# A change to a kernel

A Trainium2 kernel in raw Bass. Each change is traced through the code before it is run; then its result is given, and at the end why.

## The inputs

From the reference program:

~~~python
D_MODEL = 2048
BATCH = 1
SEQ = 256
DEPTH = 1
DEC_BATCH = 8
DEC_SEQ = 8
PAST_LEN = 2048
PAGE_SIZE = 128
MIX = D_MODEL
HEAD_DIM = 64
ATT_WIDTH = MIX // 2
N_HEADS = ATT_WIDTH // HEAD_DIM
SSM_WIDTH = MIX // 4
SSM_GROUP = 16
N_SSM_GROUPS = SSM_WIDTH // SSM_GROUP
SSM_STATE = 64
CONV_CH = MIX // 4
CONV_K = 3
ATT_PATTERNS = ((128, 1), (512, 4), (2048, 16))
ATT_SPAN = 128
ATT_BLOCK = 128
ATT_MAX_WINDOW = 2048
D_FF = -(-8 * D_MODEL // (3 * 256)) * 256
IN_COLS = 3 * ATT_WIDTH + SSM_WIDTH + 3 * CONV_CH
SPLITS = (ATT_WIDTH, 2 * ATT_WIDTH, 3 * ATT_WIDTH, 3 * ATT_WIDTH + SSM_WIDTH,
          3 * ATT_WIDTH + SSM_WIDTH + CONV_CH, 3 * ATT_WIDTH + SSM_WIDTH + 2 * CONV_CH)
DT_MIN = 0.001
DT_MAX = 0.1
RMS_EPS = 1e-6
NEG = -1e30
kernel_name = 'hymba_s5_shortconv_dilated_swa_step'
~~~

The reference program's inputs, by name, type and shape:

~~~text
x_prompt: float32 [1, 256, 2048]
x_sample: float32 [8, 8, 2048]
cache_kv: float32 [1, 8, 2048, 2, 16, 64]
state_conv: float32 [1, 8, 2, 512]
state_ssm_re: float32 [1, 8, 32, 64]
state_ssm_im: float32 [1, 8, 32, 64]
g_mix_norm: float32 [1, 2048]
w_in: float32 [1, 2048, 5120]
ssm_a_re: float32 [1, 32, 64]
ssm_a_im: float32 [1, 32, 64]
ssm_log_dt: float32 [1, 32]
ssm_b_re: float32 [1, 32, 64, 16]
ssm_b_im: float32 [1, 32, 64, 16]
ssm_c_re: float32 [1, 32, 16, 64]
ssm_c_im: float32 [1, 32, 16, 64]
ssm_d: float32 [1, 32, 16]
ssm_w_glu: float32 [1, 512, 512]
ssm_b_glu: float32 [1, 512]
conv_w: float32 [1, 3, 512]
g_out: float32 [1, 2048]
w_out: float32 [1, 2048, 2048]
g_ffn_norm: float32 [1, 2048]
w_gate: float32 [1, 2048, 5632]
w_up: float32 [1, 2048, 5632]
w_down: float32 [1, 5632, 2048]
g_final: float32 [2048]
~~~

## The kernel

This version passes the check below. Parts that the changes do not touch are left out, as marked.

~~~python
import math
from contextlib import ExitStack
import concourse.bass as bass
import numpy as np
from concourse import mybir
ALU = mybir.AluOpType
ACT = mybir.ActivationFunctionType
AX = mybir.AxisListType
F32 = mybir.dt.float32
F32R = mybir.dt.float32r
I32 = mybir.dt.int32
ds = bass.ds
P = 128
D_MODEL, SEQ, DEC_BATCH, DEC_SEQ, PAST_LEN = 2048, 256, 8, 8, 2048
NT = SEQ + DEC_BATCH * DEC_SEQ
# ... lines 16 to 28 left out
SCALE = HEAD_DIM ** -0.5
PATTERNS = ((128, 1), (512, 4), (2048, 16))
ZH, ZGB, ZGC, ZU, ZQ, ZK, ZV = 0, 4, 8, 12, 16, 24, 32
NF = 8
# ... lines 33 to 37 left out
KEYS = KEYS_OLD + 512
KEY_TILES = KEYS // P
KQ = KEYS // 4
KW = KQ + 32
KU = 2 * P
KN = KEYS // KU
KS = 4
K_PARTS = ((0, 3), (3, KN))
NP = len(K_PARTS)
# ... lines 47 to 49 left out
UNIT = 1024
# ... lines 51 to 60 left out
LATE_SLOTS = (57, 61)
LATE = len(LATE_SLOTS)
SCAN0, SCAN1, SCAN2, SCAN_END = 24, 36, 43, 65
PAIRED = 6
# ... lines 65 to 68 left out
TURN, VALUES, OUTPUT = 6, 7, 12
# ... lines 70 to 88 left out
        at = 8 * (DEC_BATCH - 1) - 32 * j
# ... lines 90 to 103 left out
V_MIX, V_OUT, V_FFN, V_FIN, V_D, V_GLU, V_CW = 0, 16, 32, 48, 64, 68, 72
V_ARE, V_AIM, V_DT = 84, 100, 116
V_END = 132
# ... lines 107 to 114 left out
        self.eng, self.sem, self.done, self.it, self.per = eng, sem, 0, None, 0
    def value(self):
        return self.done if self.it is None else self.it * self.per + self.done
    def __call__(self, ins, wait=True):
# ... lines 119 to 123 left out
        self.it, self.per, self.start = it, per, self.done
# ... lines 125 to 127 left out
        self.it = None
def build(nc, a, o):
    with ExitStack() as ctx:
        base = (nc.sbuf_base + 63) // 64 * 64
        def at(name, shape, dt=F32, offset=None):
# ... lines 133 to 136 left out
            def take(self, name, shape, dt=F32):
                t = at(name, shape, dt, self.pos)
                self.pos += (4 * int(np.prod(shape[1:])) + 31) // 32 * 32
                assert self.pos <= self.end, (name, self.pos, self.end)
                return t
        TILE = NT * 4
# ... lines 143 to 145 left out
        END = H0 + 112640
        ZEND = H0 + ZT * TILE
        assert base + END <= nc.sbuf_usable_end
        keep = Region(0, X0)
        ident = keep.take("ident", [P, P])
        ones = keep.take("ones", [P, P])
        vec = keep.take("vec", [P, V_END])
# ... lines 153 to 159 left out
        rsum = keep.take("rsum", [P, DEC_BATCH])
# ... lines 161 to 168 left out
        xs = scan_place.take("xs", [P, 2, NT])
# ... lines 170 to 191 left out
        xs_odd = at("xs_odd", [P, 2, NT], F32, H0 + ZH * TILE)
        osb_late = at("osb_late", [P, LATE, 2 * P], F32, H0 + ZH * TILE)
# ... lines 194 to 198 left out
        ptk_late = [at("ptk_late0", [P, 4, 32], F32, H0 + ZH * TILE + 16 * P), powers_place.take("ptk_late1", [P, 4, 32])]
        ah = at("ah", [P, 2 * NC, NT], F32R, H0 + ZK * TILE)
        al = at("al", [P, 2 * NC, NT], F32R, H0 + ZV * TILE)
        upper = Region(ZEND, END)
        kv = upper.take("kv", [P, KV_ROOM])
        hb_more = upper.take("hb_more", [P, 2, NT])
        sall = upper.take("sall", [P, 4, KW])
        ptk = upper.take("ptk", [P, 4, KW])
        qst = upper.take("qst", [P, 2, NF, 32])
        mask = upper.take("mask", [P, KQ])
        mask_new = upper.take("mask_new", [P, NEW_W])
# ... lines 210 to 217 stand in the diff
        ho = upper.take("ho", [P, 2, ST, STEP1])
        wglu = at("wglu", [P, NC, SSM_WIDTH], F32, static)
        cu = at("cu", [P, NC, CL], F32, static)
# ... lines 221 to 225 left out
        params = Region(early.end, early.end + 16 * KW)
# ... lines 227 to 237 left out
        ps = ctx.enter_context(nc.psum_tensor("ps", [P, 8, 512], F32))
        names = """vec_in ident_in halo_in b_in mask_in pmask_in c_in h0_in glu_in
        state_stored k_stored v_stored conv_stored stored
        ones_set sq_ready sq_added sq_used pool_sq var_ready root_ready rstd_step rstd_ready m_hi m_lo
# ... lines 242 to 249 stand in the diff
        a_hi a_lo a_gain u_turned hb_pair
        conv_taps cu_ready conv_kept conv_done m_ready pool_step dve_step
# ... lines 252 to 254 left out
        S = {n: ctx.enter_context(nc.semaphore(n)) for n in names}
# ... lines 256 to 259 left out
        GEMMS = {"gu": (a["w_gu"], N_IN + N_OUT, D_FF // 512, U_IN, 2),
# ... lines 261 to 289 left out
        def scan_parts(s):
            return [(i, part) for i in range(ST) for part in range(5) if scan_slot(i, part) == s]
# ... lines 292 to 298 stand in the diff
            r, odd = divmod(s - PROMPT0, 2)
            return [r] if 0 <= r < NF and odd == step else []
        GLU0 = PROMPT0 + 5
        def turn_order(r):
            return (0, 1)
        def fills(s):
# ... lines 305 to 313 stand in the diff
                middle.append((5, ("glu", s - GLU0)))
            if s == SUM_SSM:
                middle.append((5, ("sum", 1)))
            if s == SUM_CONV:
                middle.append((5, ("sum", 2)))
            for b in batches(s, OUTPUT):
                if b >= LATE:
# ... lines 321 to 327 stand in the diff
                end.append((5, ("po", r)))
            for r in prompt_pair(s, 1):
                end += [(6, ("ppt", r, 0)), (7, ("ppt", r, 1)), (5, ("vs", r))]
# ... lines 331 to 342 stand in the diff
            here = [("k", b, NP * i + part) for i in range(KS) for b in batches(s, i) for part in range(NP)]
            here += [("v", b, j) for b in range(DEC_BATCH) for j in range(KEY_TILES) if value_slot(b, j) == s]
# ... lines 345 to 392 left out
        def _(sy):
            def unit(u):
                if raw_last(u) is not None:
                    sy.wait_ge(S["w_lo"], RAW + raw_last(u) + 1)
                if u >= RAW_TO and raw_place(u) == RAW - 1:
                    sy.wait_ge(S["v_used"], KEY_TILES * DEC_BATCH)
                sy.dma_start(raw[:, raw_place(u), :], weight(u)).then_inc(RAW_IN[raw_place(u)], 16)
            def load_kv(n):
# ... lines 401 to 403 left out
                for kind in ("k", "v"):
                    before = [m for m in range(KV_DONE[n] + 1) if KV_ORDER[m][0] == kind]
                    if before:
                        _, b, i = KV_ORDER[before[-1]]
                        if kind == "k":
                            sy.wait_ge(S["k_used"], KS * b + i // NP + 1)
                        else:
                            sy.wait_ge(S["v_used"], KEY_TILES * b + i + 1)
# ... lines 412 to 414 left out
                if kind == "k":
                    c0, c1 = K_PARTS[i % NP]
                    src = a["ck"][KN * b + c0:KN * b + c1, :, 512 * (i // NP):512 * (i // NP) + 512].rearrange("c p n -> p c n")
                    sy.dma_start(kv_place(n).rearrange("p (c n) -> p c n", n=512), src).then_inc(KV_IN[n % KV], 16)
                else:
                    sy.dma_start(kv_place(n), a["cv"][KEY_TILES * b + i, :, :]).then_inc(KV_IN[n % KV], 16)
            def load_x(c):
                sy.dma_start(x1[:, 4 * c:4 * c + 4, :], a["xt"][:, 4 * c:4 * c + 4, :]).then_inc(S[f"x_back{c}"], 16)
            def at_slot(s):
                if s == 4:
                    sy.dma_start(ident[:], a["consts"][:, 0:P]).then_inc(S["ident_in"], 16)
                    sy.dma_start(halo[:, :, 2:], a["halo"]).then_inc(S["halo_in"], 16)
                    sy.dma_start(bmat[:], a["ssm_b"]).then_inc(S["b_in"], 16)
                if s == 8:
                    sy.dma_start(cmat[:], a["ssm_c"]).then_inc(S["c_in"], 16)
                    sy.dma_start(h0[:], a["state"]).then_inc(S["h0_in"], 16)
                    sy.dma_start(mask[:], a["consts"][:, C_PAST:C_NEW]).then_inc(S["mask_in"], 16)
                    sy.dma_start(mask_new[:], a["consts"][:, C_NEW:C_PROMPT]).then_inc(S["mask_in"], 16)
                if s == 15:
                    sy.wait_ge(S["z_done"], 4)
                    for h in range(2):
                        sy.dma_start(zr[64 * h:64 * h + 64], z[64 - 64 * h:128 - 64 * h, ZU:ZU + NC, :]).then_inc(S["u_turned"], 16)
                if s == PROMPT0 + 4:
                    sy.wait_ge(S["z_done"], 20)
                    sy.dma_start(o["kv"][:, 0:NF, :], z[:, ZK:ZV, :]).then_inc(S["k_stored"], 16)
                if s == PROMPT0 + 8:
                    sy.wait_ge(S["z_done"], 28)
                    sy.dma_start(o["kv"][:, NF:2 * NF, :], z[:, ZV:ZT, :]).then_inc(S["v_stored"], 16)
# ... lines 443 to 466 left out
            sy.dma_start(vec[:], a["vecs"]).then_inc(S["vec_in"], 16)
            sy.dma_start(x1[:, 0, :], a["xt"][:, 0, :]).then_inc(S["x_tile"], 16)
            half = slice(UNIT // 2, UNIT)
            sy.dma_start(raw[:, 0, half], weight(0)[:, half]).then_inc(RAW_IN[0], 16)
            sy.dma_start(x1[:, 1, :], a["xt"][:, 1, :]).then_inc(S["x_in0"], 16)
            for j in range(1, U_IN):
                sy.dma_start(x1[:, 2 * j:2 * j + 2, :], a["xt"][:, 2 * j:2 * j + 2, :]).then_inc(S[f"x_in{j}"], 16)
                if j == 1:
                    for kk in range(2):
                        half = slice(512 * kk, 512 * kk + 512)
                        sy.dma_start(raw[:, 1, half], weight(1)[:, half]).then_inc((S["half_next"], RAW_IN[1])[kk], 16)
# ... lines 478 to 487 left out
            def weights(which):
                src, first, pairs, units, _ = GEMMS[which]
# ... lines 490 to 507 left out
        def _(act):
# ... lines 509 to 515 left out
            def gained_high(first, c, n=4):
                for i in range(n * c, n * c + n):
                    act.activation(xh[:, i, :], x1[:, i, :], ACT.Copy, scale=vec[:, first + i:first + i + 1]).then_inc(S["m_hi"], 1)
# ... lines 519 to 521 left out
            def high(u):
                act.wait_ge(RAW_IN[raw_place(u)], 16 * raw_count(u))
                act.wait_ge(S["unit_done"], u + 1)
                act.activation(whi[:, u % SPL, :], raw[:, raw_place(u), :], ACT.Copy).then_inc(S["w_hi"], 1)
# ... lines 526 to 532 left out
            def decays(i):
                if i:
                    act.wait_ge(S["x_scan"], i)
                act.activation(dec[:], keep_m[:], ACT.Copy, scale=decay[:, i:i + 1]).then_inc(S["dec_ready"], 1)
            def mixed_high(first, tile):
                for c in range(NC):
                    act.wait_ge(S["m_ready"], (0 if first == ZU else NC) + c + 1)
                    act.activation(xh[:, tile + c, :], z[:, first + c, :], ACT.Copy).then_inc(S["m_hi"], 1)
            def queries(b):
                if b >= 2:
                    act.wait_ge(S["k_used"], KS * (b - 1))
                if b == 0:
                    act.wait_ge(S["q_zero"], 1)
                    act.wait_ge(S["z_done"], 12)
                for e in range(2):
                    h = slice(64 * e, 64 * e + 64)
                    for i in range(2):
                        act.activation(qst[h, b % 2, i:NF:2, 16 * i + 8 * e:16 * i + 8 * e + 8],
                                       z[h, ZQ + i:ZQ + NF:2, SEQ + 8 * b:SEQ + 8 * b + 8], ACT.Copy).then_inc(S["q_ready"], 1)
            def spread_maxima(b):
                act.wait_ge(S["s_max"], b + 1)
                for j in range(4):
                    act.activation(quads[0:32, j, :], smax[32 * j:32 * j + 32, 0:4], ACT.Copy).then_inc(S["s_spread"], 1)
            def spread_bias(b):
# ... lines 557 to 576 stand in the diff
                        act.activation(z[64 * e:64 * e + 64, ZQ + i:ZQ + NF:2, SEQ + 8 * b:SEQ + 8 * b + 8],
                                       src[:, :, 16 * i + 8 * e:16 * i + 8 * e + 8], ACT.Copy).then_inc(S["o_moved"], 1)
            def prompt_exponents(r):
                act.wait_ge(S["ps_max"], r + 1)
                for e in range(2):
                    for t, (lo, hi) in enumerate(((0, P), (P, 3 * P))):
                        n = 2 * e + t
                        act.activation(sp[:, e, lo:hi], sp[:, e, lo:hi], ACT.Exp, bias=pmax[:, 1, n:n + 1],
                                       scale=SCALE, accum_out=pmax[:, 2, n:n + 1]).then_inc(S["pp_exp"], 1)
            def prompt_probabilities(r):
                for n, e in enumerate(turn_order(r)):
# ... lines 588 to 590 left out
                    act.activation(ptp[:, e], ps[:, 6 + e, 0:3 * P], ACT.Copy).then_inc(S["ppt_moved"], 1)
            def att_high(i):
# ... lines 593 to 597 left out
                act.activation(ah[:, i, 0:SEQ], z[:, ZQ + i, 0:SEQ], ACT.Copy, scale=vec[:, gain:gain + 1]).then_inc(S["a_hi"], 1)
            half = slice(0, UNIT // 2)
            act.dma_start(raw[:, 0, half], weight(0)[:, half]).then_inc(S["half_in"], 16)
            act.wait_ge(S["vec_in"], 16)
            act.activation(rtmp[:, 0:1], vec[:, 0:1], ACT.Copy)
            for u in range(2):
# ... lines 604 to 606 left out
                for kk in range(2):
                    half = slice(512 * kk, 512 * kk + 512)
                    if u == 0 and kk == 1:
                        act.wait_ge(S["x_in0"], 16)
                        act.wait_ge(S["x_first"], 1)
                        act.activation(xh[:, 1, :], x1[:, 1, :], ACT.Copy, scale=vec[:, V_MIX + 1:V_MIX + 2]).then_inc(S["m_hi"], 2)
                    act.wait_ge((S[("half_in", "half_next")[u]], RAW_IN[u])[kk], 16)
                    act.activation(whi[:, u, half], raw[:, u, half], ACT.Copy).then_inc(S[("hi_first", "w_hi")[kk]], 1)
            x_high(2)
            for s in range(SLOTS):
# ... lines 617 to 619 left out
                if s == GLU0 - 1:
                    act.wait_ge(S["y_acc"], NC)
                    for c in range(NC):
                        act.activation(z[:, ZU + c, :], z[:, ZU + c, :], ACT.Gelu_apprx_tanh).then_inc(S["y_glu"], 1)
                if GLU0 <= s < GLU0 + NC:
                    c = s - GLU0
                    act.wait_ge(S["glu_done"], c + 1)
                    act.activation(ysig[:, c, :], ps[:, 5, 0:NT], ACT.Sigmoid, bias=vec[:, V_GLU + c:V_GLU + c + 1]) \
                        .then_inc(S["glu_sig"], 1)
                for r in prompt_pair(s, 0):
# ... lines 630 to 639 stand in the diff
                    act.wait_ge(S["unit_done"], SPL + N_IN - 2)
                    mixed_high(ZU, 8)
                if s == SCAN0 - 1:
# ... lines 643 to 654 left out
                if s == SUM_SSM - 1:
                    act.wait_ge(S["y_gated"], NC)
                    act.activation(sqs[:], z[:, ZU:ZU + NC, :], ACT.Square).then_inc(S["sq_ready"], 1)
# ... lines 658 to 662 left out
                if ATT0 <= s < ATT0 + 2 * NC:
                    att_high(s - ATT0)
                if s in (ATT0 + 3, ATT0 + 4):
# ... lines 666 to 674 stand in the diff
                for r in prompt_pair(s, 1):
                    prompt_probabilities(r)
                    act.wait_ge(S["vs_done"], r + 1)
                    act.activation(vs[:].rearrange("p a n -> p (a n)"), ps[:, 5, 0:2 * P], ACT.Copy).then_inc(S["vs_moved"], 1)
                if s == VN_SLOT:
# ... lines 680 to 686 stand in the diff
                if s == SAMPLE_SLOT:
                    act.wait_ge(S["o_moved"], 4 * DEC_BATCH)
                    act.activation(sqa[:, :, SEQ:NT], z[:, ZQ:ZQ + NF, SEQ:NT], ACT.Square).then_inc(S["sq_ready"], 1)
                if s == SAMPLE_SLOT + 1:
                    act.wait_ge(S["a_gain"], 1)
                    act.activation(ah[:, :, SEQ:NT], zg[:], ACT.Copy).then_inc(S["a_hi"], 1)
                for b in batches(s, -1):
                    queries(b)
                for b in batches(s, 4):
                    spread_maxima(b)
                    spread_bias(b)
# ... lines 698 to 703 stand in the diff
                    if i > 1 and scan_slot(i - 2, 4) + 1 == s:
                        sample_tables(i)
            def new_x(c):
# ... lines 707 to 717 left out
            def split(which, it, j):
# ... lines 719 to 721 left out
                act.activation(whi[:, j % SPL, :], raw[:, j % RAW, :], ACT.Copy).then_inc(S["w_hi"], 1)
# ... lines 723 to 725 left out
            def h_high(it):
                act.wait_ge(S["h_ready"], it + 1)
                act.activation(hh[:, ds(it * 4, 4), :], hm[:, ds(it * 4, 4), :], ACT.Copy).then_inc(S["h_hi"], 1)
# ... lines 729 to 749 left out
            def final_gain(tiles):
                for i in tiles:
                    gain = V_FIN + i
                    act.activation(yout[:, i, :], x1[:, i, :], ACT.Copy, scale=vec[:, gain:gain + 1]).then_inc(S["y_gain"], 1)
# ... lines 754 to 779 left out
            act.activation(rstd[:], ps[:, 4, 0:NT], ACT.Copy).then_inc(S["rstd_copied"], 1)
# ... lines 781 to 785 left out
        def _(dve):
# ... lines 787 to 792 left out
            def variance(bank, tiles, sums):
                dve.wait_ge(S["sq_used"], sums)
                v.tensor_scalar(var[:], ps[:, bank, 0:NT], 1.0 / (P * tiles), EPS, ALU.mult, ALU.add).then_inc(S["var_ready"], 1)
# ... lines 796 to 823 left out
            def evict(u, n):
# ... lines 825 to 829 left out
                bank = first_bank(group) + n
                if u < N_IN:
# ... lines 832 to 835 left out
                    v.tensor_tensor(z[:, 4 * BLOCKS[group] + n, :], ps[:, bank, 0:NT], rstd[:], ALU.mult).then_inc(S["z_done"], 1)
                else:
# ... lines 838 to 840 left out
                    v.tensor_tensor(x1[:, 4 * c + n, :], ps[:, bank, 0:NT], x1[:, 4 * c + n, :], ALU.add).then_inc(S["x_done"], 1)
            def mask_scores(b, i):
                if i == 0:
                    if b:
                        dve.wait_ge(S["p_turned"], b)
                    else:
# ... lines 847 to 853 stand in the diff
                own = slice(32 * (b // 4), 32 * (b // 4) + 32)
                at = 8 * (DEC_BATCH - 1 - b)
                valid = mask_new[own, at:at + 32].rearrange("p (a n) -> p a n", a=1).to_broadcast([32, 4, 32])
# ... lines 857 to 863 stand in the diff
                v.tensor_tensor(smax[own, 0:4], smax[own, 0:4], smax[own, 4:8], ALU.max).then_inc(S["s_max"], 1)
            def maxima(b):
                dve.wait_ge(S["s_spread"], 4 * b + 4)
                v.tensor_reduce(sbias[0:32, 4:8], quads[0:32].rearrange("p j g -> p g j"), AX.X, ALU.max).then_inc(S["s_top"], 1)
            def no_new(quadrants):
                for q in quadrants:
                    step(v.memset(sall[q, :, KQ:KW], NEG))
            def turn_probabilities(b):
                dve.wait_ge(S["p_exp"], 4 * b + 4)
                if b:
                    dve.wait_ge(S["v_used"], KEY_TILES * b)
                if b < LATE:
                    if b == 0:
                        dve.wait_ge(S["x_rot"], PAIRED)
                    step(v.transpose(ptk_late[b][:], sall[:, :, KQ:KW]), wait=False)
                v.transpose(ptk[:].rearrange("p a n -> p (a n)"), sall[:].rearrange("p a n -> p (a n)")).then_inc(S["p_turned"], 1)
                dve.wait_ge(S["p_turned"], b + 1)
# ... lines 881 to 895 stand in the diff
                    dve.wait_ge(S["x_rot"], i + 1)
                    step(v.tensor_tensor(tm[:, 0], tm[:, 0], tm[:, 3], ALU.add), wait=False)
# ... lines 898 to 923 left out
            def input_sums():
                dve.wait_ge(S["dve_step"], step.value())
                v.tensor_tensor(bmat[:, 0], btmp[:, 0], btmp[:, 1], ALU.subtract).then_inc(S["bt_ready"], 1)
                turned, re_, im_ = (x.rearrange("p (t h s) n -> p h t (s n)", h=2, s=2) for x in (bmat[:, 1], btmp[:, 2], btmp[:, 3]))
                for h in range(2):
# ... lines 929 to 935 stand in the diff
                    dve.wait_ge(S["pmask_in"], 16)
                    dve.wait_ge(S["state_done"], ST)
                else:
                    dve.wait_ge(S["ppt_done"], 2 * r)
                for e in range(2):
                    dve.wait_ge(S["ps_done"], 2 * r + e + 1)
                    for t, (lo, hi) in enumerate(((0, P), (P, 3 * P))):
                        n = 2 * e + t
                        v.tensor_tensor_reduce(out=sp[:, e, lo:hi], in0=ps[:, 6 + e, lo:hi], in1=pmask[:, lo:hi], scale=1.0, scalar=-3e38,
                                               op0=ALU.add, op1=ALU.max, accum_out=pmax[:, 0, n:n + 1]).then_inc(S["ps_masked"], 1)
# ... lines 946 to 971 left out
            for u in range(2):
                if u == 1:
                    gained_low(V_MIX, 0, 1, 2)
                for kk in range(2):
                    half = slice(512 * kk, 512 * kk + 512)
                    if u == 0 and kk == 0:
                        dve.wait_ge(S["x_tile"], 16)
                        v.tensor_scalar(xh[:, 0, :], x1[:, 0, :], vec[:, V_MIX:V_MIX + 1], None, ALU.mult).then_inc(S["x_first"], 1)
# ... lines 980 to 988 left out
            for s in range(SLOTS):
# ... lines 990 to 1033 left out
                if s == 2:
                    dve.wait_ge(S["den_ready"], 1)
                    v.reciprocal(par[:, 10, :], par[:, 10, :]).then_inc(S["den_turned"], 1)
# ... lines 1037 to 1039 left out
                if s == 12:
                    dve.wait_ge(S["c_in"], 16)
                    v.tensor_scalar(cmat[:, 1], cmat[:, 1], -1.0, None, ALU.mult).then_inc(S["c_ready"], 1)
# ... lines 1043 to 1046 left out
                if s == BT_SLOT:
                    for i in range(2):
                        dve.wait_ge(S["bt_done"], i + 1)
                        v.tensor_copy(bt[:, i].rearrange("p c n -> p (c n)"), ps[:, 6 + i, :]).then_inc(S["bt_moved"], 1)
                for n, (at, src) in enumerate(((SUM_SSM - 1, sqs), (SUM_CONV - 1, sqc))):
                    if s == at:
                        dve.wait_ge(S["sq_ready"], 5 + n)
                        step(v.tensor_tensor(src[:, 0:2], src[:, 2:4], src[:, 0:2], ALU.add))
                        v.tensor_tensor(src[:, 0], src[:, 1], src[:, 0], ALU.add).then_inc(S["sq_paired"], 1)
# ... lines 1056 to 1075 left out
                if s == SAMPLE_SLOT:
                    dve.wait_ge(S["o_moved"], 4 * DEC_BATCH)
                    gains = vec[:, V_OUT + 4:V_OUT + 4 + NF].rearrange("p (f n) -> p f n", n=1).to_broadcast([P, NF, NT - SEQ])
                    v.tensor_tensor(zg[:], z[:, ZQ:ZQ + NF, sample], gains, ALU.mult).then_inc(S["a_gain"], 1)
                if s == SAMPLE_SLOT + 2:
                    dve.wait_ge(S["a_hi"], NF + 1)
                    v.tensor_tensor(al[:, :, sample], zg[:], ah[:, :, sample].bitcast(F32), ALU.subtract).then_inc(S["a_lo"], 1)
                    dve.wait_ge(S["sq_ready"], 9)
                    att_sum(4, sample)
                    att_sum(2, sample)
# ... lines 1086 to 1102 stand in the diff
                        dve.wait_ge(S["glu_sig"], NC)
                        v.tensor_tensor(z[:, ZU + c, :], z[:, ZU + c, :], ysig[:, c, :], ALU.mult).then_inc(S["y_gated"], 1)
                if s == SUM_SSM:
                    scales_first(1, rstd_s)
                if s == SUM_SSM + 1:
                    scales_rest(1, rstd_s)
                    normed(ZU, V_OUT + 12, rstd_s)
# ... lines 1110 to 1237 left out
        def _(pool):
# ... lines 1239 to 1267 left out
            g_.memset(qst[:], 0.0).then_inc(S["q_zero"], 1)
            g_.memset(vn[:], 0.0).then_inc(S["vn_zero"], 1)
# ... lines 1270 to 1336 left out
            pool.wait_ge(S["q_zero"], 1)
# ... lines 1338 to 1388 left out
            def add_squares(src, chunks, ready):
# ... lines 1390 to 1393 left out
                g_.tensor_tensor(src[:, 0, :], src[:, 1, :], src[:, 0, :], ALU.add).then_inc(S["sq_added"], 1)
# ... lines 1395 to 1400 left out
        def _(pe):
            t_ = nc.tensor
            pe.sem_inc(S["unit_done"], SPL)
            def sums(src, tiles, bank):
                for n, i in enumerate(tiles):
                    last = t_.matmul(ps[:, bank, 0:NT], ones[:], src[:, i, :], start=(n == 0), stop=(n == len(tiles) - 1))
                last.then_inc(S["sq_used"], 1)
            def fill(bank, *key):
                name, value = BEFORE[bank, key]
                pe.wait_ge(S[name], value)
            def project(i):
                if i == 0:
# ... lines 1413 to 1445 stand in the diff
                    pe.wait_ge(KV_IN[n % KV], 16 * (n // KV + 1))
# ... lines 1447 to 1462 stand in the diff
                                     start=start, stop=stop, tile_position=(0, 32 * g))
                return last
            def values(b, j):
                if j == 0:
                    fill(4, "av", b)
                    pe.wait_ge(S["p_turned"], b + 1)
                if j == KEY_TILES - 1 and b >= LATE:
                    pe.wait_ge(S["vn_moved"], 2)
                    weigh(4, ptk[:, :, KQ:KW], vn, False, False)
# ... lines 1472 to 1481 stand in the diff
                for i in range(2):
                    last = t_.transpose(ps[:, bank, P * i:P * i + P], src[:, P * i:P * i + P], ident[:])
                last.then_inc(S["o_turned"], 1)
            def prompt_scores(r):
                for rows, keys in ((slice(0, P), slice(0, P)), (slice(P, SEQ), slice(0, SEQ))):
                    for e in range(2):
                        if rows.start == 0:
                            fill(6 + e, "ps", r, e)
                        h = slice(64 * e, 64 * e + 64)
                        last = t_.matmul(ps[:, 6 + e, rows.start:rows.start + keys.stop], z[h, ZQ + r, rows], z[h, ZK + r, keys], start=True, stop=True)
# ... lines 1492 to 1522 left out
            def middle(s):
# ... lines 1524 to 1535 left out
                if s == SUM_SSM:
                    fill(5, "sum", 1)
                    pe.wait_ge(S["sq_paired"], 1)
                    sums(sqs, [0], 5)
                if s == SUM_CONV:
                    fill(5, "sum", 2)
# ... lines 1542 to 1547 stand in the diff
                for b in range(DEC_BATCH):
# ... lines 1549 to 1557 stand in the diff
                    prompt_values(r)
                    turn_prompt(r)
                if s == BT_SLOT:
                    pe.wait_ge(S["bt_ready"], 3)
                    pe.wait_ge(S["ident_in"], 16)
                    for i in range(2):
                        fill(6 + i, "bt", i)
                        for c in range(NC):
                            last = t_.transpose(ps[:, 6 + i, P * c:P * c + P], bmat[:, i, 4 * c:4 * c + 4, :].rearrange("p s n -> p (s n)"), ident[:])
# ... lines 1567 to 1584 stand in the diff
            def inner_unit(u, j, b0):
                pe.wait_ge(S["w_hi"], u + 1)
                for src in (whi, wlo):
                    if src is wlo:
# ... lines 1589 to 1698 left out
            pe.wait_ge(S["o_moved"], 4 * DEC_BATCH)
# ... lines 1700 to 1829 left out
~~~

## The check

Each version is built for the chip and then run in the instruction-level simulator with its race detector on. The run must end, and the outputs must be finite and agree with the reference within bounds. A version can fail by a data race, a semaphore race, a deadlock, NaN or inf, wrong values, a read of memory that it has not written, or a refusal by the build. The simulator fills memory that was never written with NaN and refuses most reads of bytes that still belong to an earlier tile. The race detector takes semaphore waits and drains, with what follows from them, as order. Queue order serves between TensorE's matmuls and transposes, except in the row-tile case below; on another engine it does not order a compute instruction's write after an earlier compute instruction's read, whatever the distance. It also counts as data races, when nothing orders them, two engines on one PSUM bank and 32-partition quadrant, reads included; two matmuls from different row tiles of one tiling mode into one bank and quadrant; and two Pool instructions in which different Q7 cores both read or both write the same 16 partitions, the cores being counted from each operand's start partition. A wait on an engine's compute instruction covers its earlier compute instructions. Most reads of SBUF or PSUM bytes last written under another tensor's name are refused, padding included.

## Change 1, to the kernel above

~~~diff
--- before.py
+++ after.py
@@ -210,8 +210,9 @@
         vn = upper.take("vn", [P, ATT_WIDTH])
         osb = upper.take("osb", [P, 2 * P])
         quads = upper.take("quads", [P, 4, 4])
-        psums = upper.take("psums", [P, DEC_BATCH, 4])
-        fold = upper.take("fold", [P, 32])
+        psums = upper.take("psums", [P, 2, 4])
+        sums_at = upper.take("sums_at", [P, 4, 4])
+        sums_all = upper.take("sums_all", [P, 4])
         static = upper.pos
         bt = upper.take("bt", [P, 2, NC, P])
         cmat = upper.take("cmat", [P, 2, ST, 32])
@@ -242,8 +243,8 @@
         x_tile half_in half_next warmed hi_first lo_first cf_ready sq_joined sq_paired roots_ready rstd_spread rstd_copied
         w_hi w_lo unit_done bank_done z_done x_done free0 free1 x_att
         den_ready den_turned sin_ready sin_done bt_ready bt_done bt_moved c_ready early_done keep_ready
-        q_zero q_ready k_used s_masked s_max s_spread s_top s_bias p_exp p_turned new_masked fold_ready vn_zero
-        p_sums s_sum v_used vn_done vn_moved
+        q_zero q_ready k_used s_masked s_max s_spread s_top s_bias p_exp p_turned new_masked vn_zero
+        p_sums s_sum s_inv v_used vn_done vn_moved
         o_scaled o_turned o_moved late_done late_added
         vs_done vs_moved ps_done ps_masked ps_max pp_exp pp_norm ppt_done ppt_moved po_done po_moved
         tab_ready tab_copied dec_ready x_proj x_moved x_rot x_scan ssm_h c_done y_acc state_done y_glu glu_done glu_sig y_gated
@@ -292,7 +293,11 @@
         def projected(s):
             return [i for i in range(ST) if scan_slot(i - (i < PAIRED and i % 2), 0) == s]
         def state_bank(i):
-            return 4 if i < PAIRED and i % 2 else 6
+            if i >= PAIRED:
+                return slice(5, 7)
+            return slice(4, 6) if i % 2 else slice(6, 8)
+        def y_bank(it):
+            return 7 if it in (1, 2) else 5
         def batches(s, step):
             return [b for b in range(DEC_BATCH) if START_OF[b] + step == s]
         def prompt_pair(s, step):
@@ -305,9 +310,9 @@
             middle, end = [], []
             for i in range(ST):
                 if scan_slot(i, 4) + 2 == s and i % 4 == 3:
-                    middle.append((5, ("y", i // 4)))
+                    middle.append((y_bank(i // 4), ("y", i // 4)))
             for i in projected(s):
-                middle += [(state_bank(i), ("x", i)), (state_bank(i) + 1, ("x", i))]
+                middle += [(bank, ("x", i)) for bank in range(8)[state_bank(i)]]
             for r in prompt_pair(s, 0):
                 middle += [(6, ("ps", r, 0)), (7, ("ps", r, 1))]
             if GLU0 <= s < GLU0 + NC:
@@ -321,7 +326,7 @@
                     end.append((4, ("turn", b)))
             for step in range(KS):
                 for b in batches(s, step):
-                    end.append((6, ("score", b, step)))
+                    end.append((7, ("score", b, step)))
             for b in batches(s, VALUES):
                 end.append((4, ("av", b)))
             for r in prompt_pair(s - 2, 0):
@@ -331,12 +336,12 @@
             if s == BT_SLOT:
                 end += [(6, ("bt", 0)), (7, ("bt", 1))]
             if s == VN_SLOT:
-                end.append((7, ("vn", 0)))
+                end.append((6, ("vn", 0)))
             for b in range(LATE):
                 if s == LATE_SLOTS[b]:
-                    end.append((7, ("late", b)))
+                    end.append((6, ("late", b)))
                 if s == LATE_SLOTS[b] + 1:
-                    end.append((7, ("turn", b)))
+                    end.append((6, ("turn", b)))
             return middle, end
         KV_ORDER, KV_SLOT = [], []
         for s in range(SLOTS):
@@ -557,20 +562,30 @@
                 act.wait_ge(S["s_top"], b + 1)
                 for j in range(4):
                     act.activation(sbias[32 * j:32 * j + 32, 0:4], sbias[0:32, 4:8], ACT.Copy, scale=-SCALE).then_inc(S["s_bias"], 1)
+            def spread_sums(b):
+                act.wait_ge(S["p_exp"], 4 * b + 4)
+                if b:
+                    act.wait_ge(S["s_sum"], b)
+                for j in range(4):
+                    act.activation(sums_at[0:32, j, :], psums[32 * j:32 * j + 32, b % 2, :], ACT.Copy).then_inc(S["p_sums"], 1)
+            def deal_sums(b):
+                act.wait_ge(S["s_sum"], b + 1)
+                for g in range(4):
+                    act.activation(rsum[32 * g:32 * g + 32, b:b + 1], sums_all[0:32, g:g + 1], ACT.Copy).then_inc(S["s_inv"], 1)
             def exponent(b, groups):
                 act.wait_ge(S["s_bias"], 4 * b + 4)
                 for g in groups:
                     act.activation(sall[:, g, :], sall[:, g, :], ACT.Exp, bias=sbias[:, g:g + 1], scale=SCALE,
-                                   accum_out=psums[:, b, g:g + 1]).then_inc(S["p_exp"], 1)
+                                   accum_out=psums[:, b % 2, g:g + 1]).then_inc(S["p_exp"], 1)
             def scale_output(b):
                 act.wait_ge(S["v_used"], KEY_TILES * (b + 1))
-                act.wait_ge(S["s_sum"], b + 1)
+                act.wait_ge(S["s_inv"], 4 * b + 4)
                 if b > LATE:
                     act.wait_ge(S["o_turned"], TURNS.index(b - 1) + 1)
                 act.activation(osb_late[:, b, :] if b < LATE else osb[:], ps[:, 4, 0:2 * P], ACT.Copy, scale=rsum[:, b:b + 1]).then_inc(S["o_scaled"], 1)
             def move_output(b):
                 act.wait_ge(S["o_turned"], TURNS.index(b) + 1)
-                bank = 7 if b < LATE else 4
+                bank = 6 if b < LATE else 4
                 for e in range(2):
                     for i in range(2):
                         src = ps[64 * e:64 * e + 64, bank, P * i:P * i + P].rearrange("p (c n) -> p c n", n=32)
@@ -630,10 +645,9 @@
                     prompt_exponents(r)
                 for i in projected(s):
                     act.wait_ge(S["x_proj"], i + 1)
-                    bank = state_bank(i)
                     if i > 1:
                         act.wait_ge(S["x_rot"], i - 1 if i <= PAIRED else i)
-                    act.activation((xs if bank == 6 else xs_odd)[:], ps[:, bank:bank + 2, 0:NT], ACT.Copy).then_inc(S["x_moved"], 1)
+                    act.activation((xs_odd if i < PAIRED and i % 2 else xs)[:], ps[:, state_bank(i), 0:NT], ACT.Copy).then_inc(S["x_moved"], 1)
                 if s + 3 >= U_IN:
                     high(s + 2)
                 if s == N_IN - 2:
@@ -666,9 +680,10 @@
                     c = s - ATT0 - 3
                     act.activation(sqa[:, 4 * c:4 * c + 4, 0:SEQ], z[:, ZQ + 4 * c:ZQ + 4 * c + 4, 0:SEQ], ACT.Square).then_inc(S["sq_ready"], 1)
                 for b in batches(s, OUTPUT):
-                    scale_output(b)
                     if b >= LATE:
                         move_output(b)
+                for b in batches(s, VALUES + 4):
+                    scale_output(b)
                 for r in prompt_pair(s - 2, 0):
                     act.wait_ge(S["po_done"], r + 1)
                     act.activation(z[:, ZQ + r, 0:SEQ], ps[:, 5, 0:SEQ], ACT.Copy).then_inc(S["po_moved"], 1)
@@ -680,7 +695,7 @@
                     act.wait_ge(S["vn_done"], 1)
                     act.wait_ge(S["vn_zero"], 1)
                     for e in range(2):
-                        act.activation(vn[0:64, 512 * e:512 * e + 512], ps[64 * e:64 * e + 64, 7, :], ACT.Copy).then_inc(S["vn_moved"], 1)
+                        act.activation(vn[0:64, 512 * e:512 * e + 512], ps[64 * e:64 * e + 64, 6, :], ACT.Copy).then_inc(S["vn_moved"], 1)
                 for b in range(LATE):
                     if s == LATE_SLOTS[b] + 1:
                         move_output(b)
@@ -698,6 +713,10 @@
                     exponent(b, (0, 1))
                 for b in batches(s, 5):
                     exponent(b, (2, 3))
+                for b in batches(s, VALUES):
+                    spread_sums(b)
+                for b in batches(s, VALUES + 2):
+                    deal_sums(b)
                 for i in range(ST):
                     if i and scan_slot(i - 1, 2) + 1 == s:
                         decays(i)
@@ -847,7 +866,7 @@
                         dve.wait_ge(S["mask_in"], 32)
                         dve.wait_ge(S["early_done"], 1)
                 dve.wait_ge(S["k_used"], KS * b + i + 1)
-                v.tensor_tensor_reduce(out=sall[:, i, 0:KQ], in0=ps[:, 6, 0:KQ], in1=mask[:], scale=1.0, scalar=-3e38,
+                v.tensor_tensor_reduce(out=sall[:, i, 0:KQ], in0=ps[:, 7, 0:KQ], in1=mask[:], scale=1.0, scalar=-3e38,
                                        op0=ALU.add, op1=ALU.max, accum_out=smax[:, i:i + 1]).then_inc(S["s_masked"], 1)
                 if i < KS - 1:
                     return
@@ -857,7 +876,7 @@
                 fresh = sall[own, :, KQ:KW]
                 if b:
                     dve.wait_ge(S["new_masked"], b)
-                v.tensor_tensor(fresh, ps[own, 6, KQ:KQ + P].rearrange("p (a n) -> p a n", n=32), valid, ALU.add).then_inc(S["new_masked"], 1)
+                v.tensor_tensor(fresh, ps[own, 7, KQ:KQ + P].rearrange("p (a n) -> p a n", n=32), valid, ALU.add).then_inc(S["new_masked"], 1)
                 dve.wait_ge(S["new_masked"], b + 1)
                 step(v.tensor_reduce(smax[own, 4:8], fresh, AX.X, ALU.max))
                 dve.wait_ge(S["s_masked"], KS * b + KS)
@@ -881,15 +900,18 @@
                 if b < DEC_BATCH - 1:
                     no_new((slice(32, 64), slice(64, P)) if b + 1 < 4 else (slice(0, 32), slice(64, P)))
             def inverse_sums(b):
-                dve.wait_ge(S["p_sums"], b + 1)
-                v.reciprocal(rsum[:, b:b + 1], ps[:, 4, 2 * P:2 * P + 1]).then_inc(S["s_sum"], 1)
+                dve.wait_ge(S["p_sums"], 4 * b + 4)
+                if b:
+                    dve.wait_ge(S["s_inv"], 4 * b)
+                step(v.tensor_reduce(sums_all[0:32], sums_at[0:32].rearrange("p j g -> p g j"), AX.X, ALU.add))
+                v.reciprocal(sums_all[0:32], sums_all[0:32]).then_inc(S["s_sum"], 1)
             def scan(i, part):
                 c_, s_ = (tab[:, i % 2, j:j + 1, :].to_broadcast([P, 2, NT]) for j in range(2))
                 if part == 0:
                     dve.wait_ge(S["tab_ready"], i + 1)
                     dve.wait_ge(S["tab_copied"], i + 1)
                     dve.wait_ge(S["x_moved"], i + 1)
-                    x = xs if state_bank(i) == 6 else xs_odd
+                    x = xs_odd if i < PAIRED and i % 2 else xs
                     step(v.tensor_tensor(tm[:, 0:2], x[:], c_, ALU.mult), wait=False)
                     v.tensor_tensor(tm[:, 2:4], x[:], s_, ALU.mult).then_inc(S["x_rot"], 1)
                 if part == 1:
@@ -929,7 +951,7 @@
                     v.tensor_tensor(turned[:, 1 - h], re_[:, h], im_[:, h], ALU.add).then_inc(S["bt_ready"], 1)
             def scan_output(it):
                 dve.wait_ge(S["c_done"], 4 * it + 4)
-                v.scalar_tensor_tensor(out=z[:, ZU + it, :], in0=z[:, ZU + it, :], scalar=vec[:, V_D + it:V_D + it + 1], in1=ps[:, 5, 0:NT],
+                v.scalar_tensor_tensor(out=z[:, ZU + it, :], in0=z[:, ZU + it, :], scalar=vec[:, V_D + it:V_D + it + 1], in1=ps[:, y_bank(it), 0:NT],
                                        op0=ALU.mult, op1=ALU.add).then_inc(S["y_acc"], 1)
             def prompt_masks(r):
                 if r == 0:
@@ -1086,17 +1108,15 @@
                     v.tensor_tensor(sqa[:, 0, sample], sqa[:, 1, sample], sqa[:, 0, sample], ALU.add).then_inc(S["sq_added"], 1)
                 if s == START_OF[0] - 3:
                     dve.wait_ge(S["early_done"], 1)
-                    dve.wait_ge(S["ident_in"], 16)
                     no_new((slice(32, 64), slice(64, P)))
-                    v.tensor_reduce(fold[:], ident[:].rearrange("p (j m) -> p m j", j=4), AX.X, ALU.add).then_inc(S["fold_ready"], 1)
                 for b in batches(s, 4):
                     maxima(b)
-                for b in batches(s, VALUES + 4):
+                for b in batches(s, VALUES + 1):
                     inverse_sums(b)
                 for b in range(LATE):
                     if s == LATE_SLOTS[b]:
                         dve.wait_ge(S["late_done"], b + 1)
-                        v.scalar_tensor_tensor(out=osb_late[:, b, :], in0=ps[:, 7, 0:2 * P], scalar=rsum[:, b:b + 1], in1=osb_late[:, b, :],
+                        v.scalar_tensor_tensor(out=osb_late[:, b, :], in0=ps[:, 6, 0:2 * P], scalar=rsum[:, b:b + 1], in1=osb_late[:, b, :],
                                                op0=ALU.mult, op1=ALU.add).then_inc(S["late_added"], 1)
                 if s == GLU0 + NC - 1:
                     for c in range(NC):
@@ -1413,33 +1433,34 @@
                     pe.wait_ge(S["bt_moved"], 2)
                     pe.wait_ge(S["u_turned"], 32)
                 for plane, src in enumerate((z[:, ZU:ZU + NC, :], zr)):
-                    fill(state_bank(i) + plane, "x", i)
+                    bank = range(8)[state_bank(i)][plane]
+                    fill(bank, "x", i)
                     row = 32 * ((i + 2 * plane) % 4)
                     q = slice(row, row + 32)
-                    last = t_.matmul(ps[:, state_bank(i) + plane, 0:NT], bt[q, plane, i // 4, :], src[q, i // 4, :], start=True, stop=True,
+                    last = t_.matmul(ps[:, bank, 0:NT], bt[q, plane, i // 4, :], src[q, i // 4, :], start=True, stop=True,
                                      tile_position=(row, 0))
                 last.then_inc(S["x_proj"], 1)
             def read_out(i):
                 pe.wait_ge(S["ssm_h"], i + 1)
                 if i == 3:
                     pe.wait_ge(S["c_ready"], 1)
-                fill(5, "y", i // 4)
+                fill(y_bank(i // 4), "y", i // 4)
                 for plane in range(2):
                     for j, h in zip(range(i - 3, i + 1), hbs):
                         q = slice(32 * (j % 4), 32 * (j % 4) + 32)
-                        last = t_.matmul(ps[q, 5, 0:NT], cmat[:, plane, j, :], h[:, plane], start=(plane == 0), stop=(plane == 1),
+                        last = t_.matmul(ps[q, y_bank(i // 4), 0:NT], cmat[:, plane, j, :], h[:, plane], start=(plane == 0), stop=(plane == 1),
                                          tile_position=(0, 32 * (j % 4)))
                 last.then_inc(S["c_done"], 4)
             def scores(b, i):
                 if i == 0:
                     pe.wait_ge(S["q_ready"], 4 * (b + 1))
-                fill(6, "score", b, i)
+                fill(7, "score", b, i)
                 if i == KS - 1:
                     pe.wait_ge(S["z_done"], 20)
                     q = slice(32 * (b // 4), 32 * (b // 4) + 32)
                     for f in range(NF):
                         at = KQ + 32 * (f // 2)
-                        t_.matmul(ps[q, 6, at:at + 32], qst[:, b % 2, f, :], z[:, ZK + f, SEQ + 32 * (b // 4):SEQ + 32 * (b // 4) + 32],
+                        t_.matmul(ps[q, 7, at:at + 32], qst[:, b % 2, f, :], z[:, ZK + f, SEQ + 32 * (b // 4):SEQ + 32 * (b // 4) + 32],
                                   start=(f % 2 == 0), stop=(f % 2 == 1), tile_position=(0, 32 * (b // 4)))
                 for part, (c0, c1) in enumerate(K_PARTS):
                     n = KV_AT["k", b, NP * i + part]
@@ -1447,16 +1468,9 @@
                     keys = kv_place(n).rearrange("p (c h t j n) -> p c h t j n", h=2, t=2, j=4, n=32)
                     for half in range(2):
                         for j in range(4):
-                            last = t_.matmul(ps[32 * j:32 * j + 32, 6, 64 * c0:64 * c1], qst[:, b % 2, 2 * i + half, :],
+                            last = t_.matmul(ps[32 * j:32 * j + 32, 7, 64 * c0:64 * c1], qst[:, b % 2, 2 * i + half, :],
                                              keys[:, :, half, :, j, :], start=(half == 0), stop=(half == 1), tile_position=(0, 32 * j))
                 last.then_inc(S["k_used"], 1)
-            def sum_probabilities(b):
-                pe.wait_ge(S["fold_ready"], 1)
-                pe.wait_ge(S["p_exp"], 4 * b + 4)
-                for g in range(4):
-                    last = t_.matmul(ps[32 * g:32 * g + 32, 4, 2 * P:2 * P + 1], fold[:], psums[:, b, g:g + 1], start=True, stop=True,
-                                     tile_position=(0, 32 * g))
-                last.then_inc(S["p_sums"], 1)
             def weigh(bank, turned, vals, start, stop):
                 for g in range(4):
                     last = t_.matmul(ps[32 * g:32 * g + 32, bank, 0:2 * P], turned[:, g, :], vals[:, 2 * P * g:2 * P * g + 2 * P],
@@ -1472,10 +1486,8 @@
                 n = KV_AT["v", b, j]
                 pe.wait_ge(KV_IN[n % KV], 16 * (n // KV + 1))
                 weigh(4, ptk[:, :, 32 * j:32 * j + 32], kv_place(n), j == 0, j == KEY_TILES - 1).then_inc(S["v_used"], 1)
-                if j == KEY_TILES - 1:
-                    sum_probabilities(b)
             def turn_output(b):
-                bank, src = (4, osb) if b >= LATE else (7, osb_late[:, b, :])
+                bank, src = (4, osb) if b >= LATE else (6, osb_late[:, b, :])
                 if b >= LATE:
                     pe.wait_ge(S["o_scaled"], b + 1)
                 fill(bank, "turn", b)
@@ -1542,6 +1554,9 @@
                     pe.wait_ge(S["sq_paired"], 2)
                     sums(sqc, [0], 5)
             def end(s):
+                for b in batches(s, OUTPUT):
+                    if b >= LATE:
+                        turn_output(b)
                 for step in range(KS):
                     for b in batches(s, step):
                         scores(b, step)
@@ -1549,9 +1564,6 @@
                     for j in range(KEY_TILES):
                         if value_slot(b, j) == s:
                             values(b, j)
-                for b in batches(s, OUTPUT):
-                    if b >= LATE:
-                        turn_output(b)
                 for r in prompt_pair(s - 2, 0):
                     prompt_output(r)
                 for r in prompt_pair(s, 1):
@@ -1567,18 +1579,18 @@
                         last.then_inc(S["bt_done"], 1)
                 if s == VN_SLOT:
                     pe.wait_ge(S["z_done"], 28)
-                    fill(7, "vn", 0)
+                    fill(6, "vn", 0)
                     for i in range(4):
                         for e in range(2):
-                            last = t_.matmul(ps[64 * e:64 * e + 64, 7, P * i:P * i + P], z[:, ZV + 4 * e + i, SEQ:NT], ident[:], start=True, stop=True,
+                            last = t_.matmul(ps[64 * e:64 * e + 64, 6, P * i:P * i + P], z[:, ZV + 4 * e + i, SEQ:NT], ident[:], start=True, stop=True,
                                              tile_position=(0, 64 * e))
                     last.then_inc(S["vn_done"], 1)
                 for b in range(LATE):
                     if s == LATE_SLOTS[b]:
-                        fill(7, "late", b)
+                        fill(6, "late", b)
                         pe.wait_ge(S["vn_moved"], 2)
                         pe.wait_ge(S["p_turned"], b + 1)
-                        weigh(7, ptk_late[b], vn, True, True).then_inc(S["late_done"], 1)
+                        weigh(6, ptk_late[b], vn, True, True).then_inc(S["late_done"], 1)
                     if s == LATE_SLOTS[b] + 1:
                         pe.wait_ge(S["late_added"], b + 1)
                         turn_output(b)
~~~

### Trace

**Step 1, hunks in order.**
- Buffers: `psums` shrinks to [P,2,4]; `fold` goes; `sums_at` [P,4,4] and `sums_all` [P,4] come.
- Semaphores: `fold_ready` goes, `s_inv` comes.
- `state_bank` returns a slice: i>=6 banks 5,6; odd i<6 banks 4,5; even i<6 banks 6,7. `y_bank`: 7 for it 1,2, else 5.
- `fills`: y and x by the new banks; score 6→7; vn, late and late turn 7→6.
- ACT: `spread_sums`, `deal_sums`; `exponent` uses `b % 2`; `scale_output` waits `s_inv` and moves to slot VALUES+4 = 11; move, x and vn banks altered.
- DVE: score reads from bank 7; `inverse_sums` reduces in SBUF at slot VALUES+1 = 8; `scan_output` and the late add change bank; the fold build goes.
- PE: banks altered, `sum_probabilities` removed, `turn_output` first in `end`.

**Step 2, arithmetic of the sums.** Old: `fold[p,m]` is 1 where p%32 = m, so partition 32g+m received the sum over j of `psums[32j+m, b, g]`. New: `sums_at[0:32, j, :]` takes `psums[32*j:32*j+32, b % 2, :]`, giving element [m,j,g]. The view `"p j g -> p g j"` reduced on X sums j into `sums_all[m,g]`. The reciprocal follows, and `rsum[32 * g:32 * g + 32, b:b + 1]` takes column g. The values agree. The shapes are [32,4], [32,4,4] and [32,1]; the starts 0, 32, 64, 96 are the form that `spread_maxima` uses for the same movement. All operands are fp32 in SBUF.

**Step 3, read after write.** `spread_sums(b)` waits `p_exp >= 4*b+4`: 4 at b=0, 16 at b=3, 32 at b=7, so every accumulator has landed. DVE waits `p_sums >= 4*b+4`, the four copies of b. The reduce is issued through `step(...)` with its default `wait=True`, and the in-place reciprocal follows it. The helper's body is left out, but its call sites with `wait=False` show that the default waits. This matters because the Trainium skill's Vector page warns that a same-engine read-after-write needs a semaphore. ACT then waits `s_sum >= b+1`, and `scale_output` waits `s_inv >= 4*b+4` before using `rsum` as its scale. Each link is a counted wait.

**Step 4, can a buffer be overwritten while still read?** `sums_at`: copies of b wait `s_sum >= b`, an increment after reduce b-1. `sums_all`: the reduce of b waits `s_inv >= 4*b`, all deals of b-1. `psums` slot `b % 2` has no direct wait: `exponent(2)` rewrites what `spread_sums(0)` read, both on ACT, where queue order does not count. The chain must be indirect. `exponent(2)` comes after `deal_sums(0)` provided START_OF[0]+9 precedes START_OF[2]+4. That deal waited `s_sum >= 1`, whose producer waited `p_sums >= 4`, so the reads are over. `START_OF` is not printed. However, `sall` is single, and `mask_scores(b,0)` waits `p_turned >= b`, fed by the turn at step TURN=6, so successive starts stand several slots apart. For b=7 the pair is 5 and 7, likewise. The hazard is covered.

**Step 5, does DVE's late add see `rsum`, now an ACT write?** It waits only `late_done >= b+1`. Yet `inverse_sums(b+1)` earlier on DVE waited `s_inv >= 4*(b+1)`: 4 for b=0, 8 for b=1. Those sit at START_OF[1]+8 and START_OF[2]+8, against late slots 57 and 61. With eight batches to serve, that order is expected. The read has an order.

**Step 6, removed work.** The `ident_in` wait on DVE served only `fold`. The PE's `BT_SLOT` block keeps its own `ident_in` wait. `fold_ready` vanishes with both its user and its maker in the printed text. Column 2P of bank 4 is no longer written or read. Space: 128+128 bytes become 32+64+32, so the region shrinks.

**Step 7, x banks.** i=4 uses 6,7; i=5 uses 4,5; i=6 and 7 use 5,6. PE takes `range(8)[state_bank(i)][plane]`; ACT reads `ps[:, state_bank(i), 0:NT]`, two banks, plane order kept. `xs_odd` is chosen for odd i<6 on both ACT and DVE, as before. Row tiles differ between i=6 and i=7 in bank 5, which would conflict if overlapped; `fill(bank, "x", i)` gets its wait from `BEFORE`, built from the `fills` list that names the same banks. The building lines are left out. Each reassignment on PE has its twin in `fills`: vn 6, late 6, late turn 6, score 7, y by `y_bank`.

**Step 8, order in `end`.** The list puts a bank-4 turn before score and av. PE now does the same, so `fill(4, "av", ...)` in a shared slot waits for a turn already issued. `turn_output(b)` at slot 12 waits `o_scaled >= b+1`, produced at ACT slot 11. ACT at slot 12 waits `o_turned`, which PE issues first in `end(12)`. No cycle there. At slot 11 ACT waits `v_used >= KEY_TILES*(b+1)`; the old DVE waited for the sums issued after that same last tile at slot 11, so the tiles were due by then. The first ACT items of a slot, `high(s + 2)` among them, precede the wait.

**Step 9, can y and score on bank 7 lock?** y(1) or y(2) in `middle` precedes a score in `end`, whose fill then needs `y_acc` from DVE. If DVE were to wait for that score's `k_used` before reaching `scan_output`, PE and DVE would block each other. The DVE calls of `mask_scores` and `scan_output` lie in lines left out, so the order is not visible. It is the one place where a new DVE-to-PE dependence appears, since y formerly sat on bank 5 away from score. The printed lines show no cycle.

**Step 10, other readers of moved banks.** Score readers use `ps[:, 7, 0:KQ]` and `ps[own, 7, KQ:KQ + P]`; vn reads bank 6; late add reads bank 6; `move_output` uses 6 for b<LATE; `scan_output` uses `y_bank(it)`. No old bank number survives in the printed users.

**Step 11, weighing.** No fault is established. The riskiest new access is `exponent(b)` rewriting `psums[:, b % 2]`, closed by `act.wait_ge(S["s_sum"], b + 1)` in `deal_sums` two batches before. The residual doubt is a deadlock between y and score on bank 7, resting on unseen DVE order. A pass is expected.

Verdict before the run: it passes the check (chance of passing: 69 in 100).

### Result

The version passed the check. It also gave the right result on a Trainium2 chip.

## Why change 1 passed

A near version failed with a data race:

~~~text
PsumBankConflict: PSUM bank conflict (core 0): Activation READ(ps) and the earlier DVE READ(ps) both use PSUM bank 7, partitions 0-31, and nothing orders them: the earlier instruction is DVE instruction #353 and engine Activation is only synchronized with DVE instructions through #345.
[cut]
~~~

From that version to this one:

~~~diff
--- before.py
+++ after.py
@@ -586,5 +586,5 @@
             def move_output(b):
                 act.wait_ge(S["o_turned"], TURNS.index(b) + 1)
-                bank = 7 if b < LATE else 4
+                bank = 6 if b < LATE else 4
                 for e in range(2):
                     for i in range(2):
~~~

The easiest break was one missed bank number. Scores move to bank 7, while `vn`, the late products and their turns move to bank 6. `turn_output` writes the early batches with `(6, osb_late[:, b, :])`, so `move_output` must read the same bank; `bank = 6 if b < LATE else 4` does, after waiting `o_turned`.

The near version kept `bank = 7` there, its only differing line. Its ACT copy then read bank 7 with nothing ordering it against a DVE read of that bank. The message reports two reads of bank 7, partitions 0-31, with ACT synchronised with DVE only through #345 and not #353. It does not name the operations: #353 may be a score read `in0=ps[:, 7, 0:KQ]` or a y read in `scan_output`, and #345 may be the late add that feeds the turn. The `o_turned` chain orders that copy after the turn in bank 6, not after every DVE read of bank 7. That copy would also have taken values that are not the turned output (not run).

The rule comes from the check and the message: two engines on one bank and quadrant conflict, reads included. The Trainium skill's PSUM page agrees for ScalarE and VectorE reads.

The new sums path holds through counted waits: `p_sums`, `s_sum`, `s_inv`.

The trace in hindsight. Step 10 decided it: `move_output` reads bank 6 where `turn_output` writes.

Step 9 is false: "It is the one place where a new DVE-to-PE dependence appears".

Step 6 is false where it says "Column 2P of bank 4 is no longer written or read". The x product for odd i<6 still writes `0:NT`, 320 columns, of bank 4 and ACT reads them, so column 256 is included; only the sums left it. The slip does no harm here.

Step 11 ranked the reuse of `psums` above the bank moves; the near run shows that one missed bank number fails.

Steps 4 and 5 rest on guessed `START_OF` spacing, step 7 on the unprinted `BEFORE`, step 9 on unprinted DVE order, and step 3 on the unprinted body of `step`. The pass settles the deadlock doubt, and these orderings for the checker's run.

To carry over. When a change moves values to another PSUM bank, match the bank of every writer, reader and `fills` entry. Then check that each reader's wait orders it against the other engine's reads of that same bank and quadrant.
